# A change to a kernel

A Trainium2 kernel in Tile. Each change is traced through the code before it is run; then its result is given, and at the end why.

## The inputs

From the reference program:

~~~python
D_MODEL = 1024
BATCH = 1
SEQ = 512
DEPTH = 1
D_MIX = D_MODEL
D_RNN = D_MIX // 2
RNN_BLOCKS = 8
RNN_BW = D_RNN // RNN_BLOCKS
CONV_W = 4
RG_C = 8.0
D_ATT = D_MIX - D_RNN
HEAD_DIM = 64
N_HEADS = D_ATT // HEAD_DIM
Q_BLOCK = 128
D_FF = 2816
N_IN = 2 * D_RNN + 3 * D_ATT
EPS = 1e-6
kernel_name = "hybrid_rglru_stickbreaking_macaron"
_drawn_inputs = setup_inputs
def setup_inputs(seed: int = 0) -> dict:
    key = jax.random.key(seed)
    ks = jax.random.split(key, 24)
    f32 = jnp.float32
    def nrm(k, shape, scale):
        return jax.random.normal(k, shape, f32) * scale
    def gain(k, n):
        return 1.0 + 0.02 * jax.random.normal(k, (DEPTH, n), f32)
    a_base = jax.random.uniform(ks[13], (DEPTH, D_RNN), f32, 0.9, 0.999)
    s = a_base ** (1.0 / RG_C)
    rg_lambda = jnp.log(s) - jnp.log1p(-s)
    return {
        "x": nrm(ks[0], (BATCH, SEQ, D_MODEL), 1.0),
        "ffn1_norm": gain(ks[1], D_MODEL),
        "ffn1_w_gate": nrm(ks[2], (DEPTH, D_MODEL, D_FF), D_MODEL ** -0.5),
        "ffn1_w_up": nrm(ks[3], (DEPTH, D_MODEL, D_FF), D_MODEL ** -0.5),
        "ffn1_w_down": nrm(ks[4], (DEPTH, D_FF, D_MODEL), D_FF ** -0.5),
        "mix_norm": gain(ks[5], D_MODEL),
        "w_in": nrm(ks[6], (DEPTH, D_MODEL, N_IN), D_MODEL ** -0.5),
        "conv_w": nrm(ks[7], (DEPTH, CONV_W, D_RNN), CONV_W ** -0.5),
        "conv_b": nrm(ks[8], (DEPTH, D_RNN), 0.01),
        "rg_w_a": nrm(ks[9], (DEPTH, RNN_BLOCKS, RNN_BW, RNN_BW), RNN_BW ** -0.5),
        "rg_b_a": nrm(ks[10], (DEPTH, D_RNN), 0.01),
        "rg_w_x": nrm(ks[11], (DEPTH, RNN_BLOCKS, RNN_BW, RNN_BW), RNN_BW ** -0.5),
        "rg_b_x": nrm(ks[12], (DEPTH, D_RNN), 0.01),
        "rg_lambda": rg_lambda,
        "q_norm": gain(ks[14], HEAD_DIM),
        "k_norm": gain(ks[15], HEAD_DIM),
        "rnn_out_norm": gain(ks[16], D_RNN),
        "attn_out_norm": gain(ks[17], D_ATT),
        "w_out": nrm(ks[18], (DEPTH, D_MIX, D_MODEL), D_MIX ** -0.5),
        "ffn2_norm": gain(ks[19], D_MODEL),
        "ffn2_w_gate": nrm(ks[20], (DEPTH, D_MODEL, D_FF), D_MODEL ** -0.5),
        "ffn2_w_up": nrm(ks[21], (DEPTH, D_MODEL, D_FF), D_MODEL ** -0.5),
        "ffn2_w_down": nrm(ks[22], (DEPTH, D_FF, D_MODEL), D_FF ** -0.5),
    }
def setup_inputs(seed=0):
    import zlib
    import numpy as np
    out = dict(_drawn_inputs(seed))
    spreads = {}
    factors = {'ffn1_norm': 5.355,
     'mix_norm': 2.892,
     'rg_b_a': 64.0,
     'rg_b_x': 64.0,
     'q_norm': 8.0,
     'k_norm': 8.0,
     'rnn_out_norm': 133.124,
     'attn_out_norm': 137.052,
     'ffn2_norm': 30.559,
     'conv_b': 6.765}
    for name, (base, spread) in spreads.items():
        noise = np.random.default_rng([zlib.crc32(name.encode()), seed]).standard_normal(out[name].shape)
        drawn = base * np.exp(spread * noise) if base else spread * noise
        out[name] = __import__('jax').numpy.asarray(drawn.astype(out[name].dtype))
    for name, factor in factors.items():
        out[name] = (out[name] * factor).astype(out[name].dtype)
    return out
~~~

## The kernel

This version passes the check below. Parts that the changes do not touch are left out, as marked.

~~~python
from contextlib import ExitStack, nullcontext
import concourse.bass as bass
import concourse.tile as tile
from concourse import mybir
from concourse.masks import make_identity
from concourse._compat import with_exitstack
F32 = mybir.dt.float32
F32R = mybir.dt.float32r
BF16 = mybir.dt.bfloat16
AF = mybir.ActivationFunctionType
ALU = mybir.AluOpType
PSUM = bass.MemoryType.PSUM
P = 128
T = 512
D = 1024
KD = D // P
DFF = 2816
NF = DFF // P
DR = 512
NJ = DR // P
NB = T // P
HD = 64
NH = 8
EPS = 1e-6
RG_C = 8.0
PLAIN = 6
CHUNKS = [6, 6, 6, 4]
TH = T // 2
WARM = 9
WEIGH = (1, 4, 5, 7, 9, 10, 13, 15, 16, 19)
FILL = (4, 8, 12, 16)
REST = (18, 23, 23)
C_G1, C_GM, C_G2 = 0, 8, 16
C_CW, C_CB, C_BA, C_BX, C_LAM = 24, 40, 44, 48, 52
C_RN, C_AN, C_QN, C_KN = 56, 60, 64, 65
NVEC = 66
@with_exitstack
def hybrid_layer_kernel(
# ... lines 39 to 54 left out
):
    nc = tc.nc
    const = ctx.enter_context(tc.tile_pool(name="const", bufs=1))
    wpool = ctx.enter_context(tc.tile_pool(name="wpool", bufs=3))
    xpool = ctx.enter_context(tc.tile_pool(name="xpool", bufs=1))
    stat = ctx.enter_context(tc.tile_pool(name="stat", bufs=2))
    banks = {}
    def psum(name, **tags):
        if banks:
            banks.pop("stack").close()
        banks["stack"] = ExitStack()
        banks["pool"] = banks["stack"].enter_context(
            tc.tile_pool(name=f"ps_{name}", bufs=1, space=PSUM, reuse_waits="tile")
        )
        banks["tags"] = tags
    def f32(ap):
        return ap.bitcast(F32)
    def bank(name, tag="b"):
        return banks["pool"].tile([P, T], F32, tag=tag, name=name, bufs=banks["tags"][tag])
    mhalf = const.tile([P, 8], F32, tag="mhalf", name="mhalf")
    nc.vector.memset(mhalf, -0.5)
    warm = const.tile([P, 8], F32, tag="warm", name="warm")
    nc.scalar.activation(warm, mhalf, AF.Sigmoid)
    vec = const.tile([P, NVEC], F32, tag="vec", name="vec")
    nc.sync.dma_start(vec, vecs)
    zero = const.tile([P, 1], F32, tag="zero", name="zero")
    nc.vector.memset(zero, 0.0)
    ones = const.tile([P, P], F32, tag="ones", name="ones")
    nc.vector.memset(ones, 1.0)
    ident = const.tile([P, P], F32, tag="ident", name="ident")
    make_identity(nc, ident)
    fut = const.tile([P, P], F32, tag="fut", name="fut")
    nc.vector.memset(fut, 0.0)
    nc.gpsimd.affine_select(
        out=fut, in_=fut, pattern=[[-1, P]], compare_op=ALU.is_gt, fill=-1e30, base=0, channel_multiplier=1
    )
    ident_b = const.tile([P, P], BF16, tag="ident_b", name="ident_b")
    nc.vector.tensor_copy(ident_b, ident)
    fut_b = const.tile([P, P], BF16, tag="fut_b", name="fut_b")
    nc.vector.tensor_copy(fut_b, fut)
    x = [xpool.tile([P, T], F32, tag=f"x{k}", name=f"x{k}") for k in range(KD)]
    def weights(src, name, n=KD * P, rows=1):
        raw = wpool.tile([P, n], F32, tag="wr", name=f"r_{name}")
        nc.sync.dma_start(raw if rows == 1 else raw.rearrange("p (k m) -> p k m", k=rows), src)
        return parts(raw, name, n)
    def parts(raw, name, n):
        hi = wpool.tile([P, n], F32R, tag="wh", name=f"h_{name}", bufs=4)
        nc.scalar.copy(hi, raw)
        lo = wpool.tile([P, n], F32R, tag="wl", name=f"l_{name}", bufs=4)
        nc.vector.tensor_sub(lo, raw, f32(hi))
        return hi, lo
    def weights_early(*args):
        with tc.high_priority(offset=200):
            return weights(*args)
    def mm3(out_, wh, wl, ah, al, start, stop):
        nc.tensor.matmul(out_, wh, ah, start=start, stop=False)
        nc.tensor.matmul(out_, wh, al, start=False, stop=False)
        nc.tensor.matmul(out_, wl, ah, start=False, stop=stop)
    class Normed:
        def __init__(self, name):
            self.name = name
            self.h, self.l = {}, {}
            self.acc = None
        def add(self, xk, gain, j):
            n = self.name
            h = xpool.tile([P, T], F32R, tag="xh", name=f"xh_{n}{j}", bufs=8)
            high = nc.scalar.activation(h, xk, AF.Copy, scale=gain)
            l = xpool.tile([P, T], F32R, tag="xl", name=f"xl_{n}{j}", bufs=8)
            nc.vector.scalar_tensor_tensor(
                l, xk, gain, f32(h), op0=ALU.mult, op1=ALU.subtract
            )
            self.h[j], self.l[j] = h, l
            return high
        def square(self, xk, j, engine=None):
            n = self.name
            if self.acc is None:
                self.acc = stat.tile([P, T], F32, tag="sqa", name=f"sqa_{n}", bufs=1)
                nc.scalar.activation(self.acc, xk, AF.Square)
            else:
                sq = stat.tile([P, T], F32, tag="sq", name=f"sq_{n}{j}")
                nc.scalar.activation(sq, xk, AF.Square)
                (engine or nc.gpsimd).tensor_add(self.acc, self.acc, sq)
        def rsqrt(self, dim, tag="y"):
            n = self.name
            pt = self.pt = bank(f"pst_{n}", tag)
            for b in range(NB):
                self.summed = nc.tensor.matmul(
                    pt[:, b : b + 1],
                    self.acc[:, b * P : (b + 1) * P],
                    ones[:, 0:1],
                    start=True,
                    stop=True,
                )
            m = stat.tile([P, NB], F32, tag="m", name=f"m_{n}")
            nc.vector.tensor_scalar(
                m, pt[:, 0:NB], 1.0 / dim, EPS, op0=ALU.mult, op1=ALU.add
            )
            r = stat.tile([P, NB], F32, tag="r", name=f"r_{n}")
            nc.gpsimd.tensor_tensor(r, m, mhalf[:, 0:NB], op=ALU.pow)
            self.r = r
        def spread(self, same=False):
            n, r = self.name, self.r
            pt = self.pt if same else bank(f"psr_{n}", "y")
            for b in range(NB):
                self.spreading = nc.tensor.transpose(
                    pt[:, b * P : (b + 1) * P], r[:, b : b + 1].to_broadcast([P, P]), ident
                )
            rb = stat.tile([P, T], F32, tag="rb", name=f"rb_{n}", bufs=1)
            nc.scalar.copy(rb, pt)
            self.rb = rb
    B11, B21, B22, T1, T2, T3, T4 = range(7)
    def ffn(name, xn, wg, wu, wd, first, done):
        def products(f, between=None, tag="b"):
            n = f"{name}{f}"
            c = f % 2 * KD * P
            gh, gl = weights(wg[f // 2][:, c : c + KD * P], f"g{n}")
            uh, ul = weights(wu[f // 2][:, c : c + KD * P], f"u{n}")
            pg, pu = (bank(f"{p}{n}", tag) for p in ("pg", "pu"))
            each = ((pg, gh, gl), (pu, uh, ul))
            order = [(e, k) for e in each for k in range(KD)]
            if f == 0:
                order = [(e, k) for k in range(KD) for e in each]
            for i, ((pt, wh, wl), k) in enumerate(order):
                s = slice(k * P, (k + 1) * P)
                mm3(pt, wh[:, s], wl[:, s], xn.h[k], xn.l[k], k == 0, k == KD - 1)
                if between and i == KD - 1:
                    between()
            return pg, pu
        if first:
            ahead = first()
            ahead.append(products(len(ahead), tag="y"))
        else:
            ahead = [products(0), products(1)]
            xn.rsqrt(D)
            ahead.append(products(len(ahead), xn.spread, "y"))
        rb = xn.rb
        with tc.tile_pool(name=f"ffn_{name}", bufs=1, reuse_waits="tile") as fp:
            def flat(ap):
                return ap.rearrange("p c t -> p (c t)")
            def pair_tiles(p):
                n = f"{name}{p}"
                g = fp.tile([P, 4, TH], F32, tag="g", name=f"gg{n}", bufs=2)
                u = fp.tile([P, 4, TH], F32, tag="u", name=f"uu{n}")
                return g, u
            def split(u, p, i):
                n = f"{name}{p}"
                h = fp.tile([P, 2, T], F32R, tag=f"hh{i}", name=f"hh{n}")
                l = fp.tile([P, 2, T], F32R, tag=f"hl{i}", name=f"hl{n}")
                for t in range(2):
                    src = flat(u[:, 2 * t : 2 * t + 2, :])
                    nc.scalar.copy(h[:, t, :], src)
                    nc.vector.tensor_sub(l[:, t, :], src, f32(h[:, t, :]))
                return [(h[:, t, :], l[:, t, :]) for t in range(2)]
            def plain(p, i):
                g, u = pair_tiles(p)
                for t in range(2):
                    f = 2 * p + t
                    if f == len(ahead):
                        ahead.append(products(f))
                    gg, uu = flat(g[:, 2 * t : 2 * t + 2, :]), flat(u[:, 2 * t : 2 * t + 2, :])
                    pg, pu = ahead[f]
                    nc.vector.tensor_mul(gg, pg, rb)
                    nc.scalar.activation(gg, gg, AF.Silu)
                    nc.vector.tensor_mul(uu, pu, rb)
                    last = nc.vector.tensor_mul(uu, uu, gg)
                    if f < PLAIN - 2:
                        plain.last = last
                return split(u, p, i)
            held = {}
            def operands():
                extra = [6]
                def tiles(n):
                    if extra[0]:
                        extra[0] -= 1
                        i = extra[0]
                        return [fp.tile([P, 2, TH], F32R, tag=f"x{c}{i}", name=f"x{c}_{n}") for c in "hl"]
                    return [
                        xpool.tile([P, 2, TH], F32R, tag=f"x{c}", name=f"x{c}_{n}", bufs=8) for c in "hl"
                    ]
                for k in range(KD // 2):
                    n = f"s{name}{k}"
                    b = fp.tile([P, 8, TH], F32, tag="b", name=f"b{n}")
# ... lines 237 to 240 left out
                    nc.vector.tensor_sub(
                        b[:, 4:8:2, :], b[:, 1:4:2, :], b[:, 0:1, :].to_broadcast([P, 2, TH])
                    )
                    for o, t, m in ((5, 4, 3), (7, 5, 2)):
# ... lines 245 to 261 left out
            def matrix(w, c, p):
                n = f"{c}{name}{p}"
                q = 4 * P
                raw = fp.tile([P, 4, q], F32, tag="raw", name=f"r{n}", bufs=3)
                nc.sync.dma_start(raw, w[p].rearrange("p (s w) -> p s w", s=4))
                sums = fp.tile([P, 3, q], F32, tag="sums", name=f"s{n}", bufs=2)
# ... lines 268 to 280 left out
                def get(group):
# ... lines 282 to 284 left out
                    hi = wpool.tile([P, width], F32R, tag="wh", name=f"h_{n}{group}", bufs=4)
                    lo = wpool.tile([P, width], F32R, tag="wl", name=f"l_{n}{group}", bufs=4)
# ... lines 287 to 295 left out
                px, py = (bank(f"p{i}{n}", "b")[:, :TH] for i in "xy")
                def product(pt, group, half, b, start):
                    wh, wl = get(group)
                    for k in range(KD // 2):
                        s = slice((half * 4 + k) * P, (half * 4 + k + 1) * P)
                        bh, bl = held[k, b]
                        for i, (l, r) in enumerate(((wh, bh), (wh, bl), (wl, bh))):
                            nc.tensor.matmul(
                                pt, l[:, s], r, start=start and k == 0 and i == 0,
                                stop=k == KD // 2 - 1 and i == 2, skip_group_check=True,
                            )
# ... lines 307 to 312 left out
            def fast(p, i):
                g, u = pair_tiles(p)
                def keep(o, c):
                    def after(pt):
                        nc.scalar.copy(o[:, c, :], pt)
                    return after
                def add(o, c):
                    def after(pt):
                        nc.vector.tensor_add(o[:, c, :], pt, o[:, c, :])
                    return after
                def last_gate(pt):
                    nc.scalar.activation(g[:, 2, :], pt, AF.Silu, scale=-1.0)
                both = {}
# ... lines 326 to 373 left out
    pt = bank("warm")
    for _ in range(WARM):
        nc.tensor.matmul(pt[:, :P], ones, ones, start=True, stop=True)
    n1 = Normed("a")
    def first_products():
        with tc.tile_pool(name="first", bufs=1, reuse_waits="tile") as fi:
# ... lines 380 to 382 left out
            for i in range(len(ws)):
                raw.append(fi.tile([P, KD * P], F32, tag=f"wr{i}", name=f"first_r{i}"))
                hi.append(fi.tile([P, KD * P], F32R, tag=f"wh{i}", name=f"first_h{i}"))
                lo.append(fi.tile([P, KD * P], F32R, tag=f"wl{i}", name=f"first_l{i}"))
# ... lines 387 to 425 left out
    nm = Normed("m")
    def into(norm, c, squares=True):
        def done(k):
            done.last = norm.add(x[k], vec[:, c + k : c + k + 1], k)
            if squares:
                norm.square(x[k], k)
        return done
# ... lines 433 to 435 left out
    mp = mix.enter_context(tc.tile_pool(name="mix", bufs=2, reuse_waits="tile"))
    lam = vec[:, C_LAM : C_LAM + NJ]
    sm = [mp.tile([P, NJ], F32, tag=f"lam{i}", name=f"lam{i}", bufs=1) for i in range(5)]
# ... lines 439 to 451 left out
    half_c = mp.tile([P, NJ], F32, tag="half_c", name="half_c", bufs=1)
    nc.vector.tensor_scalar_mul(half_c, sm[4], RG_C / 2)
    neg_c = mp.tile([P, NJ], F32, tag="neg_c", name="neg_c", bufs=1)
    nc.vector.tensor_scalar_mul(neg_c, sm[4], -RG_C)
    gq = mp.tile([P, 1], F32, tag="gq", name="gq", bufs=1)
    nc.vector.tensor_scalar_mul(gq, vec[:, C_QN : C_QN + 1], HD**-0.5)
    gk = vec[:, C_KN : C_KN + 1]
    def blockdiag(src, name):
        raw = wpool.tile([P, NJ * P], F32, tag="wr", name=f"bd{name}")
        nc.sync.dma_start(raw, src)
        hi = rp.tile([P, NJ * P], F32R, tag=f"bdh{name}", name=f"bdh{name}", bufs=1)
        nc.scalar.copy(hi, raw)
        lo = rp.tile([P, NJ * P], F32R, tag=f"bdl{name}", name=f"bdl{name}", bufs=1)
        nc.vector.tensor_sub(lo, raw, f32(hi))
        return hi, lo
    def v1(c):
        return vec[:, c : c + 1]
    rnn = ExitStack()
    rp = rnn.enter_context(tc.tile_pool(name="rnn", bufs=1, reuse_waits="tile"))
    tau = rp.tile([P, NJ, T], F32, tag="tau", name="tau")
    dec = rp.tile([P, NJ, T], F32, tag="dec", name="dec")
    ix, gel, conv = [], [], []
    def project(j, between=None):
        ws = [weights_early(w_rg[c], f"{n}{j}") for c, n in ((j, "xr"), (NJ + j, "ga"))]
        pts = [bank(f"p{n}{j}", "y" if (j, n) == (0, "ga") else "b") for n in ("xr", "ga")]
# ... lines 477 to 486 left out
    def convolve(j, pr, pg):
        xr = rp.tile([P, T + 3], F32, tag="xr", name=f"xr{j}")
        nc.vector.memset(xr[:, 0:3], 0.0)
        nc.vector.tensor_mul(xr[:, 3:], pr, nm.rb)
        g = rp.tile([P, T], F32, tag=f"gel{j}", name=f"gel{j}")
        nc.vector.tensor_mul(g, pg, nm.rb)
        xc = rp.tile([P, T], F32, tag="xc", name=f"xc{j}", bufs=2)
# ... lines 494 to 500 left out
        xch = rp.tile([P, T], F32R, tag="xch", name=f"xch{j}", bufs=2)
        nc.scalar.copy(xch, xc)
        xcl = rp.tile([P, T], F32R, tag="xcl", name=f"xcl{j}", bufs=2)
        nc.vector.tensor_sub(xcl, xc, f32(xch))
        conv.append((xc, xch, xcl))
        g2 = rp.tile([P, T], F32, tag="g2", name=f"g2{j}")
# ... lines 507 to 510 left out
        nc.scalar.activation(g2, g2, AF.Sigmoid)
        nc.gpsimd.tensor_mul(g, g, g2)
        gel.append(g)
    def gate(j):
        xc, xch, xcl = conv[j]
        s = slice(j * P, (j + 1) * P)
        pa = bank(f"pa{j}", "y")
        mm3(pa, bah[:, s], bal[:, s], xch, xcl, True, True)
        px = bank(f"px{j}", "y")
        mm3(px, bxh[:, s], bxl[:, s], xch, xcl, True, True)
        nc.scalar.activation(dec[:, j, :], pa, AF.Sigmoid, bias=v1(C_BA + j))
        nc.scalar.activation(tau[:, j, :], dec[:, j, :], AF.Tanh, scale=half_c[:, j : j + 1])
        i = rp.tile([P, T], F32, tag=f"ix{j}", name=f"ix{j}")
        box["gate"] = nc.scalar.activation(i, px, AF.Sigmoid, bias=v1(C_BX + j))
        nc.gpsimd.tensor_mul(i, i, xc)
        ix.append(i)
    yrh, yrl = [], []
    box = {}
    yn = Normed("r")
    def recur():
        with tc.issue_after(box["gate"].ins):
            for j in range(NJ):
                last = nc.scalar.activation(dec[:, j, :], dec[:, j, :], AF.Exp, scale=neg_c[:, j : j + 1])
        with tc.issue_after(last.ins):
            last = nc.scalar.activation(tau, tau, AF.Sqrt)
        with tc.issue_after(last.ins):
            nc.scalar.activation(warm, mhalf, AF.Sigmoid)
        for j in range(NJ):
            nc.vector.tensor_mul(ix[j], ix[j], tau[:, j, :])
            nc.vector.scalar_tensor_tensor(
                ix[j], dec[:, j, :], 1.0, ix[j], op0=ALU.add, op1=ALU.mult
            )
            nc.vector.tensor_tensor_scan(
                tau[:, j, :], dec[:, j, :], ix[j], 0.0, op0=ALU.mult, op1=ALU.add
            )
            nc.vector.tensor_mul(gel[j], gel[j], tau[:, j, :])
            yn.square(gel[j], j, nc.vector)
    def rnn_out():
        yn.spread(same=True)
        for j in range(NJ):
            nc.vector.tensor_mul(gel[j], gel[j], yn.rb)
            h = xpool.tile([P, T], F32R, tag="xh", name=f"yrh{j}", bufs=8)
            nc.scalar.activation(h, gel[j], AF.Copy, scale=v1(C_RN + j))
            l = xpool.tile([P, T], F32R, tag="xl", name=f"yrl{j}", bufs=8)
            nc.vector.scalar_tensor_tensor(
                l, gel[j], v1(C_RN + j), f32(h), op0=ALU.mult, op1=ALU.subtract
            )
            yrh.append(h)
            yrl.append(l)
    qkT = {}
    for n in "qk":
        for p in "hl":
            qkT[n + p] = mp.tile([P, NJ, T], F32R, tag=f"{n}T{p}", name=f"{n}T{p}", bufs=1)
    v = []
    def project_qkv(c, n, between):
        pts = [bank(f"p{n}{b}", "y" if n == "v" and b > 1 else "b") for b in range(NB)]
        done = 0
        for kk in range(KD // 2):
            wh, wl = weights_early(w_qkv[c, kk], f"{n}{kk}")
            ks = (2 * kk, 2 * kk + 1)
            order = [(k, b) for k in ks for b in range(NB)]
            if kk == KD // 2 - 1 or n == "v" and kk == 0:
                order = [(k, b) for b in range(NB) for k in ks]
            for k, b in order:
                t = slice(b * P, (b + 1) * P)
                s = slice((k % 2) * DR, (k % 2 + 1) * DR)
                mm3(pts[b], nm.h[k][:, t], nm.l[k][:, t], wh[:, s], wl[:, s], k == 0, k == KD - 1)
                done += 1
                if done in between:
                    between[done]()
        return pts
    def heads(ap):
        return ap.rearrange("p (h d) -> p h d", h=NH)
    def norm_heads(n, pts):
        nats = []
        for b in range(NB):
            rb = nm.r[:, b : b + 1]
            sq = rp.tile([P, DR], F32, tag="nsq", name=f"nsq{n}{b}", bufs=1)
            nc.scalar.activation(sq, pts[b], AF.Square, scale=rb)
            m = stat.tile([P, NH], F32, tag="m8", name=f"m8{n}{b}")
            nc.vector.tensor_reduce(m, heads(sq), axis=mybir.AxisListType.X, op=ALU.add)
            nc.vector.tensor_scalar(m, m, 1.0 / HD, EPS, op0=ALU.mult, op1=ALU.add)
            r = stat.tile([P, NH], F32, tag="r8", name=f"r8{n}{b}")
            nc.gpsimd.tensor_tensor(r, m, mhalf, op=ALU.pow)
            tag, bufs = ("nat", 3) if n == "q" else (("xch", "xcl")[b % 2], 2)
            nat = rp.tile([P, DR], F32, tag=tag, name=f"nat{n}{b}", bufs=bufs)
            nc.vector.scalar_tensor_tensor(
                heads(nat),
                heads(pts[b]),
                rb,
                r.unsqueeze(2).to_broadcast([P, NH, HD]),
                op0=ALU.mult,
                op1=ALU.mult,
            )
            nats.append(nat)
        return nats
    def turn(n, nats):
        for b, nat in enumerate(nats):
            pt = bank(f"pt{n}{b}")
            for j in range(NJ):
                s = slice(j * P, (j + 1) * P)
                nc.tensor.transpose(pt[:, s], nat[:, s], ident)
            gain = gq if n == "q" else gk
            dh = qkT[n + "h"][:, :, b * P : (b + 1) * P]
            dl = qkT[n + "l"][:, :, b * P : (b + 1) * P]
            src = pt.rearrange("p (j t) -> p j t", j=NJ)
            nc.scalar.activation(dh, src, AF.Copy, scale=gain)
            nc.vector.scalar_tensor_tensor(
                dl, src, gain, f32(dh), op0=ALU.mult, op1=ALU.subtract
            )
    pj = [project(0)]
    nm.rsqrt(D)
    pj.append(project(1, nm.spread))
    bah, bal = blockdiag(bd_a, "a")
    bxh, bxl = blockdiag(bd_x, "x")
    convolve(0, *pj[0])
    convolve(1, *pj[1])
    pq = project_qkv(0, "q", {16: lambda: gate(0), 28: lambda: gate(1)})
    nq = norm_heads("q", pq)
    pj.append(project(2))
    convolve(2, *pj[2])
    turn("q", nq)
    pj.append(project(3, lambda: gate(2)))
    convolve(3, *pj[3])
    def gate_and_recur():
        gate(3)
        recur()
    pk = project_qkv(1, "k", {8: gate_and_recur})
    nk = norm_heads("k", pk)
    pv = project_qkv(
        2, "v", {9: lambda: yn.rsqrt(DR, "b"), 13: rnn_out, 27: lambda: turn("k", nk)}
    )
    for b in range(NB):
        rb = nm.r[:, b : b + 1]
        v.append(mp.tile([P, DR], F32, tag=f"v{b}", name=f"v{b}", bufs=1))
        nc.scalar.activation(v[b], pv[b], AF.Copy, scale=rb)
    rnn.close()
    psum("att", z=4, w=3, y=1)
    def project_out(k, c, yh, yl, tag, ws, after=None):
        wh, wl = ws
        pt = bank(f"po{c}_{k}", tag)
        with tc.issue_after(after.ins) if after else nullcontext():
            for j in range(NJ):
                s = slice(j * P, (j + 1) * P)
                mm3(pt, wh[:, s], wl[:, s], yh[j], yl[j], j == 0, j == NJ - 1)
        tmp = pt
        if c:
            tmp = ap.tile([P, T], F32, tag="yo", name=f"yo{c}_{k}", bufs=2)
            nc.vector.tensor_mul(tmp, pt, na.rb)
        nc.vector.tensor_add(x[k], tmp, x[k])
    def weights_out(k, c, n):
        src = w_out[k : k + n, :, c * DR : (c + 1) * DR].rearrange("k p m -> p k m")
        wh, wl = weights_early(src, f"o{c}_{k}", n * DR, n)
        return [[p[:, i * DR : (i + 1) * DR] for p in (wh, wl)] for i in range(n)]
    W = 3 * P
    with tc.tile_pool(name="att", bufs=2, reuse_waits="tile") as ap:
        beta = {}
        yah, yal = [], []
        na = Normed("t")
        def weigh(qbs, pair):
            pzs = [bank(f"pz{qbs[0]}_{h}", "z") for h in pair]
            col = 0
            parts = []
            for qb in qbs:
                n = (qb + 1) * P
                nn = max(n, 256)
                parts.append((col, n))
                both = None
                for a, b in (("qh", "kh"), ("qh", "kl"), ("ql", "kh")):
                    with tc.issue_after(both.ins) if both else nullcontext():
                        for pz, h in zip(pzs, pair):
                            j, rows = h // 2, slice((h % 2) * HD, (h % 2 + 1) * HD)
                            both = nc.tensor.matmul(
                                pz[:, col : col + nn],
                                qkT[a][rows, j, qb * P : (qb + 1) * P],
                                qkT[b][rows, j, :nn],
                                start=a + b == "qhkh",
                                stop=False,
                            )
                for pz in pzs:
                    nc.tensor.matmul(pz[:, col + n - P : col + n], ident_b, fut_b, start=False, stop=True)
                col += n
            for pz, h in zip(pzs, pair):
                u = f"{qbs[0]}_{h}"
                s = ap.tile([P, T], F32, tag="s", name=f"s{u}")
                nc.scalar.activation(s[:, :col], pz[:, :col], AF.Sigmoid, scale=-1.0)
                be = ap.tile([P, T], F32, tag="be", name=f"be{u}", bufs=5)
                nc.scalar.activation(be[:, :col], pz[:, :col], AF.Sigmoid)
                rest = ap.tile([P, T], F32, tag="rest", name=f"rest{u}")
                for c, n in parts:
                    nc.vector.tensor_tensor_scan(
                        rest[:, c : c + n - 1][:, ::-1],
                        s[:, c + 1 : c + n][:, ::-1],
                        zero.to_broadcast([P, n - 1]),
                        1.0,
                        op0=ALU.mult,
                        op1=ALU.max,
                    )
                for c, n in parts:
                    w = be[:, c : c + n - 1]
                    nc.vector.tensor_mul(w, w, rest[:, c : c + n - 1])
                beta[qbs, h] = be
        def turn_weights(qbs, h, wt):
            be = beta.pop((qbs, h))
            pw = bank(f"pw{qbs[0]}_{h}", "w")
            nb = sum(qb + 1 for qb in qbs)
            for b in range(nb):
                turned = nc.tensor.transpose(
                    pw[:, b * P : (b + 1) * P], be[:, b * P : (b + 1) * P], ident
                )
            turns.append(turned)
            c = 0
            for qb in qbs:
                n = qb + 1
                src = pw[:, c * P : (c + n) * P].rearrange("p (b q) -> p b q", b=n)
                first = max(qb - 2, 0) * P
                q = slice(qb * P - first, (qb + 1) * P - first)
                nc.scalar.copy(wt[:, first : first + 4 * W].rearrange("p (b q) -> p b q", b=4)[:, :n, q], src)
                c += n
        def attend(pair, py, ws):
            for b in range(NB):
                for i, h in enumerate(pair):
                    nc.tensor.matmul(
                        py[i * HD : (i + 1) * HD, b * P :],
                        v[b][:, h * HD : (h + 1) * HD],
                        ws[i][:, b * W + b * P : b * W + T],
                        start=b == 0,
                        stop=b == NB - 1,
                    )
        def take(j, py):
            gain = v1(C_AN + j)
            h = xpool.tile([P, T], F32R, tag="xh", name=f"yah{j}", bufs=8)
            nc.scalar.activation(h, py, AF.Copy, scale=gain)
            l = xpool.tile([P, T], F32R, tag="xl", name=f"yal{j}", bufs=8)
            nc.vector.scalar_tensor_tensor(l, py, gain, f32(h), op0=ALU.mult, op1=ALU.subtract)
            yah.append(h)
            yal.append(l)
            na.square(py, j)
        pairs = [(h, h + 1) for h in range(0, NH, 2)]
        units = []
        for pair in pairs:
            units += [((3,), pair), ((2,), pair), ((1, 0), pair)]
        turns = []
        steps, fresh = 0, iter(units)
        def ahead():
            unit = next(fresh, None)
            if unit:
                weigh(*unit)
        ahead()
        ahead()
        project_out(0, 0, yrh, yrl, "w", *weights_out(0, 0, 1))
        todo = 1
        for j, pair in enumerate(pairs):
            ws = []
            for h in pair:
                ws.append(ap.tile([P, 4 * W + P], F32, tag="wt", name=f"wt{h}", bufs=4))
            for qbs in ((3,), (2,), (1, 0)):
                for h, w in zip(pair, ws):
                    turn_weights(qbs, h, w)
                    if steps in WEIGH:
                        ahead()
                    if steps in FILL:
                        project_out(todo, 0, yrh, yrl, "z", *weights_out(todo, 0, 1))
                        todo += 1
                    steps += 1
            py = bank(f"py{j}", "y")
            attend(pair, py, ws)
            take(j, py)
        na.rsqrt(DR)
        na.spread()
        for k, step in zip(range(todo, KD), REST):
            project_out(k, 0, yrh, yrl, "z", *weights_out(k, 0, 1), turns[step])
        n2 = Normed("b")
        done = into(n2, C_G2, squares=False)
        for k in range(KD):
            after = None if k < 2 else na.summed if k == 2 else na.spreading
            if k % 2 == 0:
                two = weights_out(k, 1, 2)
            project_out(k, 1, yah, yal, "zw"[k % 2], two[k % 2], after)
            done(k)
        with tc.issue_after(done.last.ins):
            for k in range(KD):
                n2.square(x[k], k)
    mix.close()
    psum("ffn_b", b=4, y=4)
    ffn("b", n2, wg2, wu2, wd2, None, None)
    banks["stack"].close()
_INS = [
    "xT", "vecs", "wg1", "wu1", "wd1", "w_rg", "w_qkv", "bd_a", "bd_x", "w_out", "wg2", "wu2", "wd2",
]
def _layout(x, ffn1_norm, ffn1_w_gate, ffn1_w_up, ffn1_w_down, mix_norm, w_in,
# ... lines 802 to 805 left out
    def cols(v):
        return np.asarray(v).reshape(-1, P).T
    def by_block(w):
        k, n = w.shape
        return w.reshape(k // P, P, n // P, P).transpose(2, 1, 0, 3).reshape(n // P, P, k)
    def by_pairs(w):
        o = by_block(w).reshape(NF, P, KD, P)
        o = np.concatenate([o[:, :, 0::2], o[:, :, 1::2]], axis=2).reshape(NF, P, KD * P)
        o = np.concatenate([o[1::2], o[0::2]], axis=2)
        b = by_block(w)
        o[: PLAIN // 2] = np.concatenate([b[0:PLAIN:2], b[1:PLAIN:2]], axis=2)
        return o
    w = np.asarray(w_in)[0]
    qkv = w[:, 2 * DR :].reshape(KD // 2, 2, P, 3, DR).transpose(3, 0, 2, 1, 4)
    vecs = np.concatenate(
        [
# ... lines 822 to 824 left out
            cols(np.tile(np.asarray(q_norm[0]), 2)), cols(np.tile(np.asarray(k_norm[0]), 2)),
# ... lines 826 to 828 left out
    def blockdiag(b):
        b = np.asarray(b)[0]
        o = np.zeros((P, NJ, P), b.dtype)
        for n in range(2 * NJ):
            r = (n % 2) * HD
            o[r : r + HD, n // 2, r : r + HD] = b[n]
        return o.reshape(P, NJ * P)
    a = {
        "xT": np.asarray(x)[0].T.reshape(KD, P, T).transpose(1, 0, 2),
        "vecs": vecs,
        "w_rg": by_block(w[:, : 2 * DR]),
        "w_qkv": qkv.reshape(3, KD // 2, P, 2 * DR),
        "bd_a": blockdiag(rg_w_a),
        "bd_x": blockdiag(rg_w_x),
# ... lines 843 to 851 left out
def kernel(**inputs):
# ... lines 853 to 855 left out
    laid = _layout(**inputs)
    nc = bacc.Bacc("TRN2", target_bir_lowering=False, num_devices=1)
    arrays, args = {}, []
    for name in _INS:
        a = laid[name]
        arrays[f"in_{name}"] = a
        args.append(nc.dram_tensor(f"in_{name}", a.shape, mybir.dt.from_np(a.dtype), kind="ExternalInput").ap())
    args.append(nc.dram_tensor("out_yT", (P, KD, T), F32, kind="ExternalOutput").ap())
    with tile.TileContext(nc, schedule_with_timeline_sim=True) as tc:
        hybrid_layer_kernel(tc, *args)
    r = run_bass_kernel_spmd(nc, [arrays], core_ids=[0])
# ... lines 867 to 869 left out
~~~

## The check

Each version is built for the chip and then run in the instruction-level simulator with its race detector on. The run must end, and the outputs must be finite and agree with the reference within bounds. A version can fail by a data race, a semaphore race, a deadlock, NaN or inf, wrong values, a read of memory that it has not written, or a refusal by the build. The simulator fills memory that was never written with NaN and refuses most reads of bytes that still belong to an earlier tile. Tile gives a tile its slot at its first write; tiles of one tag take their slots in the order in which the code first writes them, while other ready work may be reordered; a deadlock over slots is found when the kernel is built. The race detector takes semaphore waits and drains, with what follows from them, as order. Queue order serves between TensorE's matmuls and transposes, except in the row-tile case below; on another engine it does not order a compute instruction's write after an earlier compute instruction's read, whatever the distance. It also counts as data races, when nothing orders them, two engines on one PSUM bank and 32-partition quadrant, reads included; two matmuls from different row tiles of one tiling mode into one bank and quadrant; and two Pool instructions in which different Q7 cores both read or both write the same 16 partitions, the cores being counted from each operand's start partition. A wait on an engine's compute instruction covers its earlier compute instructions. Most reads of SBUF or PSUM bytes last written under another tensor's name are refused, padding included.

## Change 1, to the kernel above

~~~diff
--- before.py
+++ after.py
@@ -27,9 +27,7 @@
 CHUNKS = [6, 6, 6, 4]
 TH = T // 2
 WARM = 9
-WEIGH = (1, 4, 5, 7, 9, 10, 13, 15, 16, 19)
-FILL = (4, 8, 12, 16)
-REST = (18, 23, 23)
+STEPS = "ZFZFZWZFWZWFZWZPWZFWZWZPWZFWZWPWWFPF"
 C_G1, C_GM, C_G2 = 0, 8, 16
 C_CW, C_CB, C_BA, C_BX, C_LAM = 24, 40, 44, 48, 52
 C_RN, C_AN, C_QN, C_KN = 56, 60, 64, 65
@@ -109,7 +107,7 @@
     def mm3(out_, wh, wl, ah, al, start, stop):
         nc.tensor.matmul(out_, wh, ah, start=start, stop=False)
         nc.tensor.matmul(out_, wh, al, start=False, stop=False)
-        nc.tensor.matmul(out_, wl, ah, start=False, stop=stop)
+        return nc.tensor.matmul(out_, wl, ah, start=False, stop=stop)
     class Normed:
         def __init__(self, name):
             self.name = name
@@ -638,7 +636,7 @@
     pk = project_qkv(1, "k", {8: gate_and_recur})
     nk = norm_heads("k", pk)
     pv = project_qkv(
-        2, "v", {9: lambda: yn.rsqrt(DR, "b"), 13: rnn_out, 27: lambda: turn("k", nk)}
+        2, "v", {9: lambda: yn.rsqrt(DR, "b"), 13: rnn_out, 22: lambda: turn("k", nk)}
     )
     for b in range(NB):
         rb = nm.r[:, b : b + 1]
@@ -652,7 +650,7 @@
         with tc.issue_after(after.ins) if after else nullcontext():
             for j in range(NJ):
                 s = slice(j * P, (j + 1) * P)
-                mm3(pt, wh[:, s], wl[:, s], yh[j], yl[j], j == 0, j == NJ - 1)
+                project_out.last = mm3(pt, wh[:, s], wl[:, s], yh[j], yl[j], j == 0, j == NJ - 1)
         tmp = pt
         if c:
             tmp = ap.tile([P, T], F32, tag="yo", name=f"yo{c}_{k}", bufs=2)
@@ -664,79 +662,105 @@
         return [[p[:, i * DR : (i + 1) * DR] for p in (wh, wl)] for i in range(n)]
     W = 3 * P
     with tc.tile_pool(name="att", bufs=2, reuse_waits="tile") as ap:
-        beta = {}
         yah, yal = [], []
         na = Normed("t")
+        marks = {}
+        for qbs in ((3,), (2,), (1, 0)):
+            w = sum(qb + 1 for qb in qbs) * P
+            m = ap.tile([P, 2 * w], F32, tag=f"m{qbs[0]}", name=f"marks{qbs[0]}", bufs=1)
+            nc.gpsimd.memset(m, 0.0)
+            for head in range(2):
+                c = head * w
+                for qb in qbs:
+                    c += (qb + 1) * P
+                    if c < 2 * w:
+                        nc.gpsimd.memset(m[:, c - 1 : c], 1.0)
+            marks[qbs] = m
+        last = []
+        def step():
+            return tc.issue_after(last[-1].ins) if last else nullcontext()
         def weigh(qbs, pair):
             pzs = [bank(f"pz{qbs[0]}_{h}", "z") for h in pair]
             col = 0
-            parts = []
             for qb in qbs:
                 n = (qb + 1) * P
                 nn = max(n, 256)
-                parts.append((col, n))
-                both = None
                 for a, b in (("qh", "kh"), ("qh", "kl"), ("ql", "kh")):
-                    with tc.issue_after(both.ins) if both else nullcontext():
-                        for pz, h in zip(pzs, pair):
-                            j, rows = h // 2, slice((h % 2) * HD, (h % 2 + 1) * HD)
+                    with step():
+                        for i, h in enumerate(pair):
+                            rows = slice(i * HD, (i + 1) * HD)
                             both = nc.tensor.matmul(
-                                pz[:, col : col + nn],
-                                qkT[a][rows, j, qb * P : (qb + 1) * P],
-                                qkT[b][rows, j, :nn],
+                                pzs[i][:, col : col + nn],
+                                qkT[a][rows, h // 2, qb * P : (qb + 1) * P],
+                                qkT[b][rows, h // 2, :nn],
                                 start=a + b == "qhkh",
                                 stop=False,
                             )
-                for pz in pzs:
-                    nc.tensor.matmul(pz[:, col + n - P : col + n], ident_b, fut_b, start=False, stop=True)
+                    last.append(both)
+                for half in range(2):
+                    with step():
+                        for i in range(2):
+                            rows = slice((i + half) % 2 * HD, (i + half) % 2 * HD + HD)
+                            both = nc.tensor.matmul(
+                                pzs[i][:, col + n - P : col + n],
+                                ident_b[rows, :],
+                                fut_b[rows, :],
+                                start=False,
+                                stop=half == 1,
+                            )
+                    last.append(both)
                 col += n
-            for pz, h in zip(pzs, pair):
-                u = f"{qbs[0]}_{h}"
-                s = ap.tile([P, T], F32, tag="s", name=f"s{u}")
-                nc.scalar.activation(s[:, :col], pz[:, :col], AF.Sigmoid, scale=-1.0)
-                be = ap.tile([P, T], F32, tag="be", name=f"be{u}", bufs=5)
-                nc.scalar.activation(be[:, :col], pz[:, :col], AF.Sigmoid)
-                rest = ap.tile([P, T], F32, tag="rest", name=f"rest{u}")
-                for c, n in parts:
-                    nc.vector.tensor_tensor_scan(
-                        rest[:, c : c + n - 1][:, ::-1],
-                        s[:, c + 1 : c + n][:, ::-1],
-                        zero.to_broadcast([P, n - 1]),
-                        1.0,
-                        op0=ALU.mult,
-                        op1=ALU.max,
-                    )
-                for c, n in parts:
-                    w = be[:, c : c + n - 1]
-                    nc.vector.tensor_mul(w, w, rest[:, c : c + n - 1])
-                beta[qbs, h] = be
-        def turn_weights(qbs, h, wt):
-            be = beta.pop((qbs, h))
-            pw = bank(f"pw{qbs[0]}_{h}", "w")
+            u = f"{qbs[0]}_{pair[0]}"
+            s = ap.tile([P, 2, col], F32, tag="s", name=f"s{u}")
+            be = ap.tile([P, 2, col], F32, tag="be", name=f"be{u}", bufs=3)
+            rest = ap.tile([P, 2, col], F32, tag="rest", name=f"rest{u}", bufs=1)
+            for i in range(2):
+                nc.scalar.activation(s[:, i, :], pzs[i][:, :col], AF.Sigmoid, scale=-1.0)
+            for i in range(2):
+                nc.scalar.activation(be[:, i, :], pzs[i][:, :col], AF.Sigmoid)
+            flat = [t.rearrange("p h c -> p (h c)") for t in (s, be, rest)]
+            n = 2 * col - 1
+            nc.vector.tensor_tensor_scan(
+                flat[2][:, :n][:, ::-1],
+                flat[0][:, 1:][:, ::-1],
+                marks[qbs][:, 1:][:, ::-1],
+                1.0,
+                op0=ALU.mult,
+                op1=ALU.max,
+            )
+            nc.vector.tensor_mul(flat[1][:, :n], flat[1][:, :n], flat[2][:, :n])
+            return be
+        def turn_weights(qbs, be, ws):
             nb = sum(qb + 1 for qb in qbs)
-            for b in range(nb):
-                turned = nc.tensor.transpose(
-                    pw[:, b * P : (b + 1) * P], be[:, b * P : (b + 1) * P], ident
-                )
-            turns.append(turned)
-            c = 0
-            for qb in qbs:
-                n = qb + 1
-                src = pw[:, c * P : (c + n) * P].rearrange("p (b q) -> p b q", b=n)
-                first = max(qb - 2, 0) * P
-                q = slice(qb * P - first, (qb + 1) * P - first)
-                nc.scalar.copy(wt[:, first : first + 4 * W].rearrange("p (b q) -> p b q", b=4)[:, :n, q], src)
-                c += n
+            pws = [bank(f"pw{qbs[0]}_{i}", "w") for i in range(2)]
+            for i, (pw, wt) in enumerate(zip(pws, ws)):
+                with step():
+                    for b in range(nb):
+                        turned = nc.tensor.transpose(
+                            pw[:, b * P : (b + 1) * P], be[:, i, b * P : (b + 1) * P], ident
+                        )
+                last.append(turned)
+                c = 0
+                for qb in qbs:
+                    n = qb + 1
+                    src = pw[:, c * P : (c + n) * P].rearrange("p (b q) -> p b q", b=n)
+                    first = max(qb - 2, 0) * P
+                    q = slice(qb * P - first, (qb + 1) * P - first)
+                    to = wt[:, first : first + 4 * W].rearrange("p (b q) -> p b q", b=4)[:, :n, q]
+                    nc.scalar.copy(to, src)
+                    c += n
         def attend(pair, py, ws):
             for b in range(NB):
-                for i, h in enumerate(pair):
-                    nc.tensor.matmul(
-                        py[i * HD : (i + 1) * HD, b * P :],
-                        v[b][:, h * HD : (h + 1) * HD],
-                        ws[i][:, b * W + b * P : b * W + T],
-                        start=b == 0,
-                        stop=b == NB - 1,
-                    )
+                with step():
+                    for i, h in enumerate(pair):
+                        both = nc.tensor.matmul(
+                            py[i * HD : (i + 1) * HD, b * P :],
+                            v[b][:, h * HD : (h + 1) * HD],
+                            ws[i][:, b * W + b * P : b * W + T],
+                            start=b == 0,
+                            stop=b == NB - 1,
+                        )
+                last.append(both)
         def take(j, py):
             gain = v1(C_AN + j)
             h = xpool.tile([P, T], F32R, tag="xh", name=f"yah{j}", bufs=8)
@@ -747,39 +771,30 @@
             yal.append(l)
             na.square(py, j)
         pairs = [(h, h + 1) for h in range(0, NH, 2)]
-        units = []
-        for pair in pairs:
-            units += [((3,), pair), ((2,), pair), ((1, 0), pair)]
-        turns = []
-        steps, fresh = 0, iter(units)
-        def ahead():
-            unit = next(fresh, None)
-            if unit:
-                weigh(*unit)
-        ahead()
-        ahead()
-        project_out(0, 0, yrh, yrl, "w", *weights_out(0, 0, 1))
-        todo = 1
-        for j, pair in enumerate(pairs):
-            ws = []
-            for h in pair:
-                ws.append(ap.tile([P, 4 * W + P], F32, tag="wt", name=f"wt{h}", bufs=4))
-            for qbs in ((3,), (2,), (1, 0)):
-                for h, w in zip(pair, ws):
-                    turn_weights(qbs, h, w)
-                    if steps in WEIGH:
-                        ahead()
-                    if steps in FILL:
-                        project_out(todo, 0, yrh, yrl, "z", *weights_out(todo, 0, 1))
-                        todo += 1
-                    steps += 1
-            py = bank(f"py{j}", "y")
-            attend(pair, py, ws)
-            take(j, py)
+        units = [(qbs, pair) for pair in pairs for qbs in ((3,), (2,), (1, 0))]
+        scored, turned, ws, done_f, done_p = [], 0, {}, 0, 0
+        for what in STEPS:
+            if what == "Z":
+                scored.append(weigh(*units[len(scored)]))
+            elif what == "W":
+                qbs, pair = units[turned]
+                if pair not in ws:
+                    ws[pair] = [ap.tile([P, 4 * W + P], F32, tag="wt", name=f"wt{h}", bufs=4) for h in pair]
+                turn_weights(qbs, scored[turned], ws[pair])
+                turned += 1
+            elif what == "F":
+                w = weights_out(done_f, 0, 1)
+                with step():
+                    project_out(done_f, 0, yrh, yrl, "z", *w)
+                last.append(project_out.last)
+                done_f += 1
+            else:
+                py = bank(f"py{done_p}", "y")
+                attend(pairs[done_p], py, ws[pairs[done_p]])
+                take(done_p, py)
+                done_p += 1
         na.rsqrt(DR)
         na.spread()
-        for k, step in zip(range(todo, KD), REST):
-            project_out(k, 0, yrh, yrl, "z", *weights_out(k, 0, 1), turns[step])
         n2 = Normed("b")
         done = into(n2, C_G2, squares=False)
         for k in range(KD):
~~~

### Trace

1. The hunks in the diff's order.
   - Constants: `WEIGH`, `FILL` and `REST` give way to the 36-character `STEPS`.
   - `mm3` returns its last matmul.
   - `turn("k", nk)` moves from product 27 to product 22 of `pv`, touching tag `b` banks of the mix PSUM pool.
   - `project_out.last` keeps that last matmul.
   - In pool `att`, new `marks` tiles `m3`, `m2`, `m1` are filled by Pool. A `last`/`step()` chain is added.
   - `weigh`: both heads of a pair share `s`, `be`, `rest` of shape [P, 2, col], with one scan. The mask matmul is split into two halves of 64 rows.
   - `turn_weights` handles both heads with two `w` banks, and `attend` joins the chain.
   - The driver becomes a loop over `STEPS`, and the late `project_out` loop goes.

2. `STEPS` count. Z stands at positions 1, 3, 5, 7, 10, 13, 15, 18, 21, 23, 26, 29: twelve. W stands at 6, 9, 11, 14, 17, 20, 22, 25, 28, 30, 32, 33: twelve. F stands at 2, 4, 8, 12, 19, 27, 34, 36: eight. P stands at 16, 24, 31, 35: four. Those match 12 units, 12 turns, KD = 8 and 4 pairs. Before each P there are 4, 7, 10 and 12 W steps against the 3, 6, 9 and 12 needed, so `attend` finds its `wt` tiles written.

3. Can tag `be` with three slots deadlock? Z at 7 (unit 3) needs unit 0 turned, which W at 6 does. Z at 10 needs W at 9, Z at 15 needs W at 14, and Z at 29 (unit 11) needs unit 8, turned by the ninth W at 28. Each release precedes its claim in code order. For `wt` with four slots, pair 2 first writes at W 22, after the `attend` of pair 0 at 16. For `z=4`, two banks per Z and one per F are released by ACT reads or the Vector add, neither of which waits on later TensorE work. For `w=3`, two banks per W are released by `nc.scalar.copy(to, src)`. No cycle follows.

4. Does the joined scan give the same products? The old scan restarted at each part with 1.0. The new one runs right to left over 2·col−1 elements, computing `max(s[t+1]*state, marks[t+1])`. For `(1, 0)`, w = 384: head 0 gives marks at 255 and 383, head 1 at 639, and c = 768 is skipped by `c < 2 * w`. At t = 382 the result is max(s[383]·state, 1) = 1, where the old code gave s[383]·1. `fut` keeps 0 only where row − column > 0, so the last column of a diagonal block is masked in every row: s there is sigmoid(1e30) = 1 and `be` is 0. The two agree. At t = 383 `rest` carries a stray product, multiplied into a zero `be`. For `(3,)`, w = 512, the only mark is at 511. The arithmetic holds.

5. Unwritten reads: `rest` is written on 0..2col−2, and the multiply reads `[:, :n]`, the same range. `s` and `be` are written whole, by two ACT passes each. `marks` is zeroed whole before the columns, by Pool with every write starting at partition 0, so each Q7 core keeps its own partitions. `pzs[i][:, :col]` is covered by the score matmuls; unit `(1, 0)` reaches column 512 and reads 384.

6. Space, in bytes per partition. The `att` pool: s 8192, be 12288, rest 4096, marks 4096 + 3072 + 3072, wt 4·6656 = 26624, yo 4096; total 65536. The others: wpool 45056 (taking the unseen width as at most 1024), xpool 49152, const about 2432, stat about 8448, mix about 41216. The sum is about 211840 against about 208 KiB. It fits by about 1 KiB on the printed lines; lines 439 to 451 are left out and could hold further small tiles, so the margin is not exact.

7. Moving `turn("k")` to 22: `pts[0]` and `pts[1]` of `pv` hold tag `b` banks at 22 just as at 27, and the `yn.pt` bank is released by the copy in `rnn_out` at 13. The set of held banks is the same. The mix pool's counts are in left-out lines, and nothing printed depends on the change.

8. Now the split mask. With pair (0, 1), unit `(3,)`, the TensorE order at the end of the group is:
   - scores into `pzs[0]` from rows 0–63 and into `pzs[1]` from rows 64–127;
   - half 0: `pzs[0]` from rows 0–63, then `pzs[1]` from rows 64–127;
   - half 1: `pzs[0]` from rows 64–127, then `pzs[1]` from rows 0–63.

   The line is `rows = slice((i + half) % 2 * HD, (i + half) % 2 * HD + HD)`. Numerically both halves of `ident_b.T @ fut_b` reach each bank once, so the sum is right. But each operand has 64 partitions, so rows 0–63 and rows 64–127 are two row tiles of the 64-row mode. Both write columns 384..511 of `pzs[0]`, all four quadrants.

9. Does something order half 0 and half 1 on `pzs[0]`? The old mask matmul used all 128 rows, a different mode, so it never set one 64-row tile against the other in a bank; the old scores kept one row tile per bank. In the new code `with step():` is `tc.issue_after`, which records a NoSync edge: issue order on one engine with no semaphore. The Trainium skill's PSUM page says different row tiles may not access one bank at the same time and software must synchronise them, and that such pairs raise the collision error or silently give wrong sums. Tile gives two TensorE instructions queue order only, and that is not enough across row tiles.

10. Does an intervening instruction supply an order? Between the two writes to `pzs[0]` stands only the half 0 matmul into `pzs[1]` on rows 64–127. It makes the later instruction wait for its own row tile, not for rows 0–63. ACT reads `pzs[0]` only after half 1, so no wait by another engine returns to TensorE in between. The scores from rows 0–63 are also unordered against half 1. No line closes this.

11. Remaining places: `attend` keeps 128-row operands with outputs on partitions 0–63 and 64–127, separate quadrants. The transposes are 128-row. `project_out` is 128-row in its own bank. `last` and `turned` inside the functions do not clash with the outer names: `turn_weights` assigns its own local `turned`.

12. Weighing. The schedule string, slots, scan and coverage hold, and space fits narrowly. The mask halves put two row tiles of one mode into one PSUM bank and quadrant with only queue order, in the very first `weigh` and in every later one, on every schedule. The expected outcome is a data race reported at the half 1 mask matmuls.

Verdict before the run: it fails with a data race (chance of passing: 5 in 100).

### Result

The version failed with a data race.

~~~text
PsumBankConflict: PSUM bank conflict (core 0): PE WRITE(pz3_0_4618) and the earlier PE WRITE(pz3_0_4618) both use PSUM bank 0, partitions 0-31, and nothing orders them: the earlier instruction is PE instruction #2737 and engine PE is only synchronized with PE instructions through #2711. PSUM collision: two Tensor Engine matmuls from different row tiles (stationary operands at SBUF partitions 0 and 64, tiling mode 64x128) write the same PSUM bank quadrant (partitions 0-127 and 0-127) without ordering. The PE array runs different row tiles of one tiling mode concurrently; on trn2 this is NRT error 1004 (PSUM_COLLISION) at 4 or more fp32 columns per matmul and silently wrong sums at 1-2 columns.
Prior Instruction I-4626 :  PE Matmult out=[dt.float32@pz3_0_4618_set+384:[[512, 128], [1, 128]]] in=[dt.bfloat16@fut_b_89_set:[[128, 64], [1, 128]], dt.bfloat16@ident_b_87_set:[[128, 64], [1, 128]]] start_tensor_calc=False stop_tensor_calc=False tile_size=(64, 128) tile_position=(0, 0) ldweights=False 
Current Instruction I-4628 :  PE Matmult out=[dt.float32@pz3_0_4618_set+384:[[512, 128], [1, 128]]] in=[dt.bfloat16@fut_b_89_set+8192:[[128, 64], [1, 128]], dt.bfloat16@ident_b_87_set+8192:[[128, 64], [1, 128]]] start_tensor_calc=False stop_tensor_calc=True tile_size=(64, 128) tile_position=(64, 0) ldweights=False  update:S[PE_49]+=9
~~~

## Trying a fix

Steps 8 to 10 found this. I-4626 is half 0 on `pz3_0` with `tile_position=(0, 0)`, and I-4628 is half 1 with `tile_position=(64, 0)`. PE #2737 lies beyond the synchronized #2711. The mask needs one 128-row matmul per bank, kept inside the `step()` chain.

~~~diff
--- before.py
+++ after.py
@@ -698,16 +698,10 @@
                             )
                     last.append(both)
-                for half in range(2):
-                    with step():
-                        for i in range(2):
-                            rows = slice((i + half) % 2 * HD, (i + half) % 2 * HD + HD)
-                            both = nc.tensor.matmul(
-                                pzs[i][:, col + n - P : col + n],
-                                ident_b[rows, :],
-                                fut_b[rows, :],
-                                start=False,
-                                stop=half == 1,
-                            )
-                    last.append(both)
+                with step():
+                    for pz in pzs:
+                        both = nc.tensor.matmul(
+                            pz[:, col + n - P : col + n], ident_b, fut_b, start=False, stop=True
+                        )
+                last.append(both)
                 col += n
             u = f"{qbs[0]}_{pair[0]}"
~~~

Each mask matmul again spans all 128 rows, as in the passing kernel, so no bank meets two 64-row tiles within a unit. The scores keep one row tile per bank, and slots are reused only after ACT or Vector reads. Tile sizes and bank counts stay unchanged. The remaining risk is a fault hidden behind this early one, in the joined scan, the `marks` tiles or the reordered units; the recount finds none. Chance of passing: 88 in 100.

The patched version passed the check.

The run confirms the cure in simulation, and the patched version was not run on a chip. It gives up the 64-row mask tiles and their possible overlap, and keeps the rest of change 1. The cause's "The mask needs one 128-row matmul per bank" is too strong, since semaphore waits wherever a bank passes from one row tile to the other would also do. No other printed place needs mending, and no hunk was tested alone.

## Why change 1 failed

The deciding rule is in the Trainium skill's PSUM page: two row tiles of one tiling mode may not access one bank and quadrant at once, and software must synchronise them. Before the change, the mask used one 128-row matmul per bank and query block, and the scores of a bank kept to one row tile.

A chip would be harmed: the page measured the collision error at 4 or more fp32 columns per matmul, and this write has 128.

The trace in hindsight. Steps 8 to 10 decided it, and the message bears out the bank, the row tiles and the missing order. That `issue_after` gives only issue order comes from the code's semantics, not from the message.

Step 4 is right in "the last column of a diagonal block is masked in every row": `fut` is 0 only where row − column > 0, and no row exceeds column 127. The patched version keeps the joined scan, and its outputs agreed with the reference.

Step 6's narrow fit rested on left-out lines and an assumed width. The patched version changes no tile size and was built and ran, which settles that it fits. Step 7 leaned on unseen bank counts, and the build shows no slot deadlock.

To carry over. When a matmul is split along its contraction rows into tiles of one tiling mode, check for each PSUM bank and quadrant that all its partial products come from one row tile, or that a wait or an explicit drain separates them; an issue-order edge on TensorE does not.
